# Reordering the tail of the MoE expert pipeline: the last expert's gate marks and their transpose are done one step earlier, and the PSUM banks of the split last down-projection are swapped

A Trainium2 kernel in raw Bass, reviewed for correctness before it was run.

## The reference

~~~python
import math
import jax, jax.numpy as jnp
from jax import lax
import numpy as np
D_MODEL = 1024
BATCH = 1
SEQ = 256
DEPTH = 1
DEC_BATCH = 8
DEC_SEQ = 1
PAST_LEN = 2048
PAGE_SIZE = 128
MIX_W = D_MODEL
CONV_W = MIX_W // 2
CONV_GROUPS = 4
CONV_K = 3
RET_W = MIX_W // 2
RET_HEADS = 4
RET_HD = RET_W // RET_HEADS
RET_CHUNK = 128
ROPE_BASE = 10000.0
PROJ_W = 3 * CONV_W + 4 * RET_W
N_EXPERTS = 32
TOP_K = 4
D_FF = D_MODEL
SWIGLU_LIMIT = 7.0
SWIGLU_ALPHA = 1.702
EXPERT_BLOCK = 128
RMS_EPS = 1e-6
GN_EPS = 1e-5
kernel_name = "hymba_conv_retention_moe_step"
def rmsnorm(x, g):
    xf = x.astype(jnp.float32)
    y = xf * lax.rsqrt(jnp.mean(xf * xf, axis=-1, keepdims=True) + RMS_EPS)
    return (y * g.astype(jnp.float32)).astype(x.dtype)
def rotary(x, positions):
    half = x.shape[-1] // 2
    inv = ROPE_BASE ** (-jnp.arange(half, dtype=jnp.float32) / half)
    ang = positions.astype(jnp.float32)[:, None] * inv[None, :]
    cos, sin = jnp.cos(ang), jnp.sin(ang)
    x1, x2 = x[..., :half], x[..., half:]
    return jnp.concatenate([x1 * cos - x2 * sin, x1 * sin + x2 * cos], axis=-1)
def retention_chunk(S, q, k, v, log_gamma):
    c = q.shape[2]
    pos = jnp.arange(c, dtype=jnp.float32)
    diff = pos[:, None] - pos[None, :]
    causal = diff >= 0
    lg = log_gamma[:, None, None]
    decay = jnp.where(causal, jnp.exp(lg * jnp.where(causal, diff, 0.0)), 0.0)
    scores = jnp.einsum('bhqd,bhkd->bhqk', q, k) * decay[None]
    inner = jnp.einsum('bhqk,bhkd->bhqd', scores, v)
    xi = jnp.exp(log_gamma[:, None] * (pos[None, :] + 1.0))
    cross = jnp.einsum('bhqd,bhde->bhqe', q * xi[None, :, :, None], S)
    zeta = jnp.exp(log_gamma[:, None] * (c - 1.0 - pos[None, :]))
    S_new = jnp.exp(log_gamma * c)[None, :, None, None] * S + jnp.einsum(
        'bhkd,bhke->bhde', k * zeta[None, :, :, None], v)
    return S_new, inner + cross
def retention(q, k, v, S0, log_gamma):
    B, H, L, hd = q.shape
    c = min(RET_CHUNK, L)
    n = L // c
    def to_chunks(t):
        return t.reshape(B, H, n, c, hd).transpose(2, 0, 1, 3, 4)
    S, o = lax.scan(lambda s, qkv: retention_chunk(s, qkv[0], qkv[1], qkv[2], log_gamma),
                    S0, (to_chunks(q), to_chunks(k), to_chunks(v)))
    o = o.transpose(1, 2, 0, 3, 4).reshape(B, H, L, hd)
    return o, S
def token_mixer(xn, pos_offset, conv_state, ret_state, w_in, conv_w, ret_norm, w_out):
    B, L, _ = xn.shape
    proj = xn @ w_in
    cuts = [CONV_W, 2 * CONV_W, 3 * CONV_W, 3 * CONV_W + RET_W,
            3 * CONV_W + 2 * RET_W, 3 * CONV_W + 3 * RET_W]
    xc, gb, gc, q, k, v, g = jnp.split(proj, cuts, axis=-1)
    u = gc * xc
    buf = jnp.concatenate([conv_state.astype(u.dtype), u], axis=1)
    conv_out = sum(conv_w[j] * buf[:, j:j + L] for j in range(CONV_K))
    a_out = gb * conv_out
    new_conv = buf[:, L:]
    positions = pos_offset + jnp.arange(L, dtype=jnp.int32)
    def heads(t):
        return t.astype(jnp.float32).reshape(B, L, RET_HEADS, RET_HD).transpose(0, 2, 1, 3)
    qh = rotary(heads(q), positions)
    kh = rotary(heads(k), positions) * (RET_HD ** -0.5)
    vh = heads(v)
    log_gamma = jnp.log(1.0 - 2.0 ** (-5.0 - jnp.arange(RET_HEADS, dtype=jnp.float32)))
    o, new_ret = retention(qh, kh, vh, ret_state.astype(jnp.float32), log_gamma)
    mu = jnp.mean(o, axis=-1, keepdims=True)
    var = jnp.mean((o - mu) ** 2, axis=-1, keepdims=True)
    o = (o - mu) * lax.rsqrt(var + GN_EPS)
    o = o * ret_norm.astype(jnp.float32).reshape(RET_HEADS, RET_HD)[None, :, None, :]
    o = o.transpose(0, 2, 1, 3).reshape(B, L, RET_W).astype(xn.dtype)
    r_out = jax.nn.silu(g) * o
    y = jnp.concatenate([a_out, r_out], axis=-1) @ w_out
    return y, new_conv, new_ret
def moe(xn, w_router, b_router, w_up, b_up, w_down, b_down):
    Bt, L, D = xn.shape
    x = xn.reshape(-1, D)
    T = x.shape[0]
    logits = (x @ w_router + b_router).astype(jnp.float32)
    top_vals, top_idx = lax.top_k(logits, TOP_K)
    gates = jax.nn.softmax(top_vals, axis=-1).astype(x.dtype)
    N = T * TOP_K
    flat_e = top_idx.reshape(-1).astype(jnp.int32)
    order = jnp.argsort(flat_e).astype(jnp.int32)
    sorted_e = flat_e[order]
    counts = jnp.bincount(flat_e, length=N_EXPERTS).astype(jnp.int32)
    padded = (counts + EXPERT_BLOCK - 1) // EXPERT_BLOCK * EXPERT_BLOCK
    start = jnp.cumsum(counts) - counts
    pend = jnp.cumsum(padded)
    pstart = pend - padded
    dest = pstart[sorted_e] + (jnp.arange(N, dtype=jnp.int32) - start[sorted_e])
    n_blocks = -(-N // EXPERT_BLOCK) + N_EXPERTS
    R = n_blocks * EXPERT_BLOCK
    row_token = jnp.full((R,), T, jnp.int32).at[dest].set(order // TOP_K)
    x_pad = jnp.concatenate([x, jnp.zeros((1, D), x.dtype)], axis=0)
    x_rows = x_pad[row_token].reshape(n_blocks, EXPERT_BLOCK, D)
    block_e = jnp.clip(jnp.searchsorted(pend, jnp.arange(n_blocks, dtype=jnp.int32) * EXPERT_BLOCK,
                                        side='right'), 0, N_EXPERTS - 1)
    def expert_block(args):
        xb, e = args
        h = xb @ w_up[e] + b_up[e]
        h_glu = jnp.minimum(h[:, :D_FF], SWIGLU_LIMIT)
        h_lin = jnp.clip(h[:, D_FF:], -SWIGLU_LIMIT, SWIGLU_LIMIT)
        act = h_glu * jax.nn.sigmoid(SWIGLU_ALPHA * h_glu) * (h_lin + 1.0)
        return act @ w_down[e] + b_down[e]
    y_rows = lax.map(expert_block, (x_rows, block_e)).reshape(R, D)
    dest_of_assign = jnp.zeros((N,), jnp.int32).at[order].set(dest)
    y_assign = y_rows[dest_of_assign].reshape(T, TOP_K, D)
    y = jnp.einsum('tk,tkd->td', gates, y_assign)
    return y.reshape(Bt, L, D)
def decoder_layer(x, pos_offset, conv_state, ret_state, norm_mix, w_in, conv_w, ret_norm,
                  w_out, norm_ffn, w_router, b_router, w_up, b_up, w_down, b_down):
    mix, new_conv, new_ret = token_mixer(rmsnorm(x, norm_mix), pos_offset, conv_state, ret_state,
                                         w_in, conv_w, ret_norm, w_out)
    h = x + mix
    h = h + moe(rmsnorm(h, norm_ffn), w_router, b_router, w_up, b_up, w_down, b_down)
    return h, new_conv, new_ret
def setup_inputs(seed: int = 0) -> dict:
    key = jax.random.key(seed)
    ks = jax.random.split(key, 20)
    f32 = jnp.float32
    nrm = lambda k, s, sc: jax.random.normal(k, s, f32) * sc
    return {
        "x_prompt": nrm(ks[0], (BATCH, SEQ, D_MODEL), 1.0),
        "x_sample": nrm(ks[1], (DEC_BATCH, DEC_SEQ, D_MODEL), 1.0),
        "state_conv": nrm(ks[2], (DEPTH, DEC_BATCH, CONV_K - 1, CONV_W), 1.0),
        "state_ret": nrm(ks[3], (DEPTH, DEC_BATCH, RET_HEADS, RET_HD, RET_HD), 0.5),
        "norm_mix": 1.0 + nrm(ks[4], (DEPTH, D_MODEL), 0.02),
        "w_in": nrm(ks[5], (DEPTH, D_MODEL, PROJ_W), D_MODEL ** -0.5),
        "conv_w": nrm(ks[6], (DEPTH, CONV_K, CONV_W), CONV_K ** -0.5),
        "ret_norm": 1.0 + nrm(ks[7], (DEPTH, RET_W), 0.02),
        "w_out": nrm(ks[8], (DEPTH, MIX_W, D_MODEL), MIX_W ** -0.5),
        "norm_ffn": 1.0 + nrm(ks[9], (DEPTH, D_MODEL), 0.02),
        "w_router": nrm(ks[10], (DEPTH, D_MODEL, N_EXPERTS), D_MODEL ** -0.5),
        "b_router": nrm(ks[11], (DEPTH, N_EXPERTS), 0.01),
        "w_up": nrm(ks[12], (DEPTH, N_EXPERTS, D_MODEL, 2 * D_FF), D_MODEL ** -0.5),
        "b_up": nrm(ks[13], (DEPTH, N_EXPERTS, 2 * D_FF), 0.01),
        "w_down": nrm(ks[14], (DEPTH, N_EXPERTS, D_FF, D_MODEL), D_FF ** -0.5),
        "b_down": nrm(ks[15], (DEPTH, N_EXPERTS, D_MODEL), 0.01),
        "norm_final": 1.0 + nrm(ks[16], (D_MODEL,), 0.02),
    }
def reference(x_prompt, x_sample, state_conv, state_ret, norm_mix, w_in, conv_w, ret_norm,
              w_out, norm_ffn, w_router, b_router, w_up, b_up, w_down, b_down, norm_final):
    hp, hs = x_prompt, x_sample
    conv_p, ret_p, conv_s, ret_s = [], [], [], []
    for l in range(DEPTH):
        params = (norm_mix[l], w_in[l], conv_w[l], ret_norm[l], w_out[l], norm_ffn[l],
                  w_router[l], b_router[l], w_up[l], b_up[l], w_down[l], b_down[l])
        zero_conv = jnp.zeros((hp.shape[0], CONV_K - 1, CONV_W), hp.dtype)
        zero_ret = jnp.zeros((hp.shape[0], RET_HEADS, RET_HD, RET_HD), jnp.float32)
        hp, cp, rp = decoder_layer(hp, 0, zero_conv, zero_ret, *params)
        hs, cs, rs = decoder_layer(hs, PAST_LEN, state_conv[l], state_ret[l], *params)
        conv_p.append(cp); ret_p.append(rp); conv_s.append(cs); ret_s.append(rs)
    y_prompt = rmsnorm(hp, norm_final)
    y_sample = rmsnorm(hs, norm_final)
    return (y_prompt, y_sample, jnp.stack(conv_p), jnp.stack(ret_p), jnp.stack(conv_s), jnp.stack(ret_s))
_drawn_inputs = setup_inputs
def setup_inputs(seed=0):
    import zlib
    import numpy as np
    out = dict(_drawn_inputs(seed))
    spreads = {}
    factors = {'ret_norm': 4.154, 'b_router': 2.799, 'b_up': 8.0, 'b_down': 22.117, 'norm_final': 8.176}
    for name, (base, spread) in spreads.items():
        noise = np.random.default_rng([zlib.crc32(name.encode()), seed]).standard_normal(out[name].shape)
        drawn = base * np.exp(spread * noise) if base else spread * noise
        out[name] = __import__('jax').numpy.asarray(drawn.astype(out[name].dtype))
    for name, factor in factors.items():
        out[name] = (out[name] * factor).astype(out[name].dtype)
    return out
~~~

## The kernel before

This version passed the check below.

Parts that the change does not touch are left out, as marked.

~~~python
from contextlib import ExitStack
import concourse.bass as bass
from concourse import mybir
F32 = mybir.dt.float32
BF16 = mybir.dt.bfloat16
I32 = mybir.dt.int32
U32 = mybir.dt.uint32
ALU = mybir.AluOpType
ACT = mybir.ActivationFunctionType
AX = mybir.AxisListType
P = 128
D = 1024
SEQ = 256
NS = 8
T = SEQ + NS
CT = 3
CONV_W = 512
HEADS = 4
HD = 128
CHUNK = 128
PROJ = 7 * 512
E = 32
TOP = 4
FF = 1024
KT = D // P
CAP = 64
OVER = -(-T // CAP)
LIMIT = 7.0
ALPHA = 1.702
RMS_EPS = 1e-6
GN_EPS = 1e-5
W = 256
UC = 4
DC = 2
CPR = UC + DC
FIRST = CPR
RING = 9
HALVES = 10
PAIRED = (6, 28)
LAST = E * CPR
TOK = [(0, 128), (128, 128), (256, NS)]
FIRST_IN = (2, 0, 1)
XC, GB, GC, Q, K, V, G = range(7)
ORDER = [K, Q, V, GC, XC, G, GB]
def hybrid_layer(nc, x_prompt, x_sample, state_conv, state_ret, norm_mix, w_in, conv_w, ret_norm, w_out,
# ... lines 46 to 54 left out
    with ExitStack() as top:
        def make(ctx):
            def sb(name, shape, dt=F32):
                return ctx.enter_context(nc.sbuf_tensor(name, shape, dt))
            return sb
        def sem(name):
            return top.enter_context(nc.semaphore(name))
# ... lines 62 to 83 left out
        bank = top.enter_context(nc.psum_tensor("bank", [P, 8, 512], F32))
# ... lines 85 to 124 left out
        with ExitStack() as ph:
# ... lines 126 to 170 left out
            UPPER, MEAN, ONES, DECAY = 0, 1, 2, 3
            HTS, COUNT, BUP = 4, 7, (7, 2)
            PART, LOGIT, RANK = (1, 1, 1), (0, 0, 7), (4, 4, 5)
# ... lines 174 to 263 left out
            ONEH = CT * TOP * E
# ... lines 265 to 267 left out
            BU = (64, 96)
# ... lines 269 to 276 left out
            XT = [[bank[:, 4 + 2 * c + half, :].rearrange("p (k t) -> p k t", k=4) for half in range(2)] for c in range(2)]
# ... lines 278 to 305 left out
            spread_copied = sem("spread_copied")
            h_copied = sem("h_copied")
            ht_psum = sem("ht_psum")
            biased = sem("biased")
            clamped = sem("clamped")
            lin_ready = sem("lin_ready")
            lin_used = sem("lin_used")
            sig_ready = sem("sig_ready")
            act_ready = sem("act_ready")
            y_copied = sem("y_copied")
            comb_psum = sem("comb_psum")
            comb_added = sem("comb_added")
            ranks_moved = sem("ranks_moved")
            pe_passed = sem("pe_passed")
            dve_passed = sem("dve_passed")
            gt_psum = sem("gt_psum")
            gt_ready = sem("gt_ready")
            late_in = sem("late_in")
            bias_psum = sem("bias_psum")
            bias_added = sem("bias_added")
            last_in = [sem(f"last_in{p}") for p in range(2)]
            fin_part = sem("fin_part")
            fin_eps = sem("fin_eps")
            weighed_again = sem("weighed_again")
            fin_redone = sem("fin_redone")
            fin_weighted = sem("fin_weighted")
            fin_rows = sem("fin_rows")
            fin_scale = sem("fin_scale")
            fin_chain = sem("fin_chain")
            fin_ssq = sem("fin_ssq")
            fin_ready = sem("fin_ready")
            stored = sem("stored")
            counted = sem("counted")
            gates_ready = sem("gates_ready")
            block = ph.enter_context(nc.Block())
            w_in_v = w_in[0].rearrange("(k p) n -> p k n", p=P)
            def mix_src(j):
                at = ORDER[j // 2] * 512 + j % 2 * W
                return w_in_v[:, :, at:at + W]
            def out_src(i):
                n, late = i // 2, i % 2
                rows = slice(0, 4 * P) if late else slice(4 * P, 8 * P)
                return w_out[0, rows, n * 512:(n + 1) * 512].rearrange("(k p) w -> p k w", p=P)
            def store_states(sp):
                sp.wait_ge(s2_ready, 1)
                sp.dma_start(ret_prompt[0, 0].rearrange("h d e -> d h e"), state1).then_inc(state1_out, 16)
                sp.wait_ge(snew, 1)
                sp.dma_start(ret_sample[0].rearrange("b h (x d) e -> (b h x) d e", x=4), state).then_inc(state_out, 16)
                sp.wait_ge(ncv_rows, 1)
                sp.dma_start(conv_prompt[0, 0], nc_rows[0:2, :]).then_inc(out_done, 16)
                sp.dma_start(conv_sample[0, :, 1, :], nc_rows[2:2 + NS, :]).then_inc(out_done, 16)
            H, Y, X, HT, C = 0, 2, 3, 4, 6
            YL, CL = (Y, H), (C, HT)
            SUMS = CT * (E + 1)
            BIAS = 20
            FOLD = 26
            def ring(s):
                r = s % RING
                return ring_a[:, r, :] if r < FIRST else ring_b[:, r - FIRST, :]
            def ups_done(n):
                return place["u", n, UC - 1] + 1 if isinstance(n, int) else LAST + UC + (n - E) * CPR
            def downs_done(n):
                return place["d", n, DC - 1] + 1 if isinstance(n, int) else LAST + CPR + (n - E) * CPR
            def landings(r):
                return 16 * seen[r]
            def greatest_load(eng):
                eng.wait_ge(counted, 1)
                return eng.value_load(most[0:1, 0:1], min_val=0, max_val=T)
            def each_overflow(eng, greatest, body, at_round=None, after=None):
                k = eng.alloc_register(f"rounds_{eng.engine.name}")
                eng.reg_mov(k, 0)
                with eng.If(greatest > CAP):
                    with eng.Fori(1, OVER) as r:
                        if at_round is not None:
                            at_round(r)
                        with eng.Fori(0, E) as e:
                            count = eng.value_load(counts[0:1, bass.ds(e, 1)], min_val=0, max_val=T)
                            with eng.If(count > r * CAP):
                                body(e, eng.snap(k, min_val=0, max_val=E * OVER))
                                eng.reg_add(k, k, 1)
                    if after is not None:
                        after(eng.snap(k, min_val=0, max_val=E * OVER))
                return eng.snap(k, min_val=0, max_val=E * OVER)
            @block.sync
            def _(sp):
                sp.dma_start(x_tok[:, 0, :], x_prompt[0, 0:P]).then_inc(x_in[0], 16)
                sp.dma_start(x_tok[:, 1, :], x_prompt[0, P:SEQ]).then_inc(x_in[1], 16)
                sp.dma_start(rows[8:12, :], ret_norm.rearrange("a (k p) -> (a k) p", p=P)).then_inc(rows_in, 16)
                sp.dma_start(rows[12:24, :], conv_w[0].rearrange("j (m p) -> (j m) p", p=P)).then_inc(rows_in, 16)
                sp.dma_start(rows[24:88, :], state_conv[0].rearrange("b j (m p) -> (b j m) p", p=P)).then_inc(rows_in, 16)
                sp.dma_start(rows[88:96, :], norm_ffn.rearrange("a (k p) -> (a k) p", p=P)).then_inc(rows_in, 16)
                sp.dma_start(g_pairs, norm_ffn[0].rearrange("(c n) -> c n", c=4)).then_inc(rows_in, 16)
                sp.dma_start(g_fours, norm_ffn[0].rearrange("(c n) -> c n", c=2)).then_inc(rows_in, 16)
                sp.dma_start(w_ring[:, 0], mix_src(0)).then_inc(win[0], 16)
                sp.dma_start(square[:], c_square[:, 1:8, :]).then_inc(const_in, 16)
                sp.dma_start(rope[:], c_rope).then_inc(const_in, 16)
                sp.dma_start(xi[:], c_xi[:, 0:HEADS, :]).then_inc(const_in, 16)
                sp.dma_start(zeta[:], c_xi[:, HEADS, 0:HEADS]).then_inc(const_in, 16)
                sp.dma_start(route[:], c_route).then_inc(const_in, 16)
                sp.dma_start(w_ring[:, 1], mix_src(1)).then_inc(win[1], 16)
                sp.dma_start(slots[:], c_slots).then_inc(slots_in, 16)
                sp.dma_start(state, state_ret[0].rearrange("b h (x d) e -> (b h x) d e", x=4)).then_inc(state_in, 16)
                sp.dma_start(w_rt[:], w_router[0].rearrange("(k p) e -> p k e", p=P)).then_inc(misc_in, 16)
                sp.dma_start(b_rt[:], b_router.partition_broadcast(P)[:, 0, :]).then_inc(misc_in, 16)
                for half, p0 in enumerate(BU):
# ... lines 411 to 537 left out
            def _(pe):
# ... lines 539 to 816 left out
                def turn_x(n):
# ... lines 818 to 820 left out
                    mm.then_inc(xt_psum, 1)
                def turn_marks(n, gathered):
                    pe.wait_ge(marks_gated, n + 1)
                    pe.wait_ge(xs_ready, gathered)
# ... lines 825 to 837 left out
                def turn_h(n):
# ... lines 839 to 841 left out
                    for j in range(KT):
                        mm = pe.transpose(bank[:, HT + j // 4, j % 4 * P:(j % 4 + 1) * P], h_rows[:, j * P:(j + 1) * P],
                                          ident[:])
                    mm.then_inc(ht_psum, 1)
# ... lines 846 to 854 left out
                def combine(n, c):
                    t0, m = TOK[c]
                    at_bank = C
                    if isinstance(n, int) and n == E - 2:
                        at_bank = CL[c % 2]
                        pe.wait_ge(comb_added, CT * (E - 2) + max(c - 1, 0))
                        if c == 0:
                            pe.wait_ge(y_copied, n + 1)
                            pe.wait_ge(spread_copied, n + 1)
                    elif isinstance(n, int):
                        if n + c:
                            pe.wait_ge(comb_added, CT * n + c)
                        if c == 0:
                            if n == 0:
                                pe.wait_ge(gt_ready, 1)
                            elif n - 1 in range(BIAS - 2, BIAS - 2 + CT):
                                pe.wait_ge(bias_added, n - BIAS + 2)
                            pe.wait_ge(y_copied, n + 1)
                            pe.wait_ge(spread_copied, n + 1)
                    else:
                        pe.wait_ge(comb_added, CT + CT * n + c)
                        if c == 0:
                            pe.wait_ge(y_copied, n + 2)
                            pe.wait_ge(spread_copied, n + 1)
                        pe.sem_inc(pe_passed, 1)
# ... lines 880 to 898 left out
                def down_last(p, j, src):
                    for half in range(2):
                        mm = pe.matmul(bank[half * CAP:(half + 1) * CAP, YL[p], 0:256], av_last[:, j, :],
                                       src[:, j * 512 + half * 256:j * 512 + (half + 1) * 256],
                                       start=(j == 0), stop=(j == KT - 1))
                    return mm
                def combine_last(p, c):
# ... lines 906 to 908 left out
                    if c == 0:
                        pe.wait_ge(y_copied, E + p)
                        pe.wait_ge(spread_copied, E)
                    for half in range(2):
                        at = slice(half * CAP, (half + 1) * CAP)
                        mm = pe.matmul(bank[0:m, CL[i % 2] + half, 0:256], spread[at, (E - 1) % 2, t0:t0 + m],
                                       y_rows[at, p * 256:(p + 1) * 256], start=True, stop=True)
                    mm.then_inc(comb_psum, 1)
                def bias(c):
                    t0, m = TOK[c]
                    pe.wait_ge(gt_ready, 1)
                    pe.wait_ge(late_in, 16)
                    pe.wait_ge(comb_added, CT * (BIAS + c - 1))
                    for half in range(2):
                        mm = pe.matmul(bank[0:m, C + half, :], gt[:, t0:t0 + m], b_down_sb[:, half * 512:(half + 1) * 512],
                                       start=True, stop=True)
                    mm.then_inc(bias_psum, 1)
                def await_half(s, half):
                    halved = RING - 1 <= s < RING + HALVES
                    if half == 0 and halved:
                        pe.wait_ge(half_in[s - RING + 1], 16)
                    if half == halved and s - 1 not in pairs:
                        r, count = signal[s]
                        pe.wait_ge(landed[r], count)
                def ups(n):
                    if n:
                        pe.wait_ge(xs_ready, n + 1)
                        pe.wait_ge(h_copied, 2 * n)
                    else:
                        pe.wait_ge(first_half, 4)
                    for j in range(KT):
                        if n == 0 and j == 2:
                            pe.wait_ge(xs_ready, 1)
                        s = place["u", n, j // 2]
                        await_half(s, j % 2)
                        mm = up(n, j, part(s, j))
                        if j % 2:
                            mm.then_inc(mm_done, 1)
                        elif s < HALVES:
                            mm.then_inc(half_used, 1)
                        if j == 0 and n == 1:
                            turn_h(0)
                        if j == 0 and n == 0:
                            pe.wait_ge(xg_copied, 1)
                            turn_first(1).then_inc(xt_psum, 1)
                        if j == 1 and n == 0:
                            turn_bias(range(8, 2 * FF // P)).then_inc(bu_psum, 1)
                        if j == (1 if n else 4) and n < E - 1:
                            gather(n + 1)
                        if j == (3 if n else 6) and n < E - 1:
                            turn_x(n + 1)
                        if j == 5 and n > 0:
                            turn_marks(n - 1, min(n + 2, E))
                        if j == 6 and n == 0:
                            pe.wait_ge(bu_ready, 2)
                            for i, c in enumerate((0, 2, 1)):
                                mm = pe.matmul(bank[:, COUNT, 0:E], square[:, ONES, :], mask[:, c, :],
                                               start=(i == 0), stop=(i == CT - 1))
                            mm.then_inc(rank_psum, 1)
                            pe.wait_ge(gates_ready, 1)
                            for c, (t0, m) in enumerate(TOK):
                                mm = pe.transpose(bank[0:E, C, t0:t0 + m], gates[0:m, c, :], ident[0:m, 0:m])
                            mm.then_inc(gt_psum, 1)
                        at = (0, 1, 3) if n == E - 1 else (2, 4, 6)
                        if j in at and n > 1:
                            combine(n - 2, at.index(j))
                def downs(n):
                    pe.wait_ge(act_ready, n + 1)
                    if n:
                        pe.wait_ge(y_copied, n)
                    for i in range(KT // 2):
                        s = place["d", n, i // 2]
                        await_half(s, i % 2)
                        mm = down(i, part(s, i))
                        if i % 2:
                            mm.then_inc(mm_done, 1)
                        elif s < HALVES:
                            mm.then_inc(half_used, 1)
                        if i == 0 and n + 1 in range(BIAS, BIAS + CT):
                            bias(n + 1 - BIAS)
                        if i == 0 and n < E - 1:
                            turn_h(n + 1)
                def downs_last():
                    pe.wait_ge(act_ready, E)
                    pe.wait_ge(y_copied, E - 1)
                    for p in range(2):
                        s = place["d", E - 1, p]
                        r, count = signal[s]
                        pe.wait_ge(landed[r], count)
                        for j in range(KT):
                            if j == KT // 2:
                                pe.wait_ge(last_in[p], 16)
                            mm = down_last(p, j, ring(s))
                            if j == KT - 1:
                                mm.then_inc(mm_done, 1)
                            if p == 0 and j in (1, 3, 5):
                                combine(E - 2, j // 2)
                            if p == 0 and j == 4:
                                turn_marks(E - 1, E)
                            if p == 1 and j in (1, 4):
                                combine_last(0, j // 4)
                    combine_last(0, 2)
                    for c in range(CT):
                        combine_last(1, c)
                ups(0)
                ups(1)
                downs(0)
                for n in range(2, E):
                    ups(n)
                    downs(n - 1)
                downs_last()
                def overflow(e, k):
                    n = k + E
                    gather(n)
                    turn_x(n)
                    turn_marks(n, n + 1)
                    pe.wait_ge(h_copied, 2 * n)
                    for j in range(UC):
                        pe.wait_ge(landed[j], k * 16 + landings(j) + 16)
                        up(n, 2 * j, part(j, 0))
                        up(n, 2 * j + 1, part(j, 1)).then_inc(mm_done, 1)
                    turn_h(n)
                    pe.wait_ge(act_ready, n + 1)
                    for i in range(DC):
                        pe.wait_ge(landed[UC + i], k * 16 + landings(UC + i) + 16)
                        down(2 * i, part(UC + i, 0))
                        down(2 * i + 1, part(UC + i, 1)).then_inc(mm_done, 1)
                    for c in range(CT):
                        combine(n, c)
                each_overflow(pe, greatest_load(pe), overflow)
            @block.scalar
            def _(act):
                act.dma_start(x_tok[0:NS, 2, :], x_sample.rearrange("b s d -> (b s) d")).then_inc(x_in[2], 16)
                act.dma_start(ident[:], c_square[:, 0, :]).then_inc(ident_in, 16)
                act.dma_start(rows[0:8, :], norm_mix.rearrange("a (k p) -> (a k) p", p=P)).then_inc(norm_in, 16)
                for i, c in enumerate(FIRST_IN):
                    n = TOK[c][1]
                    act.wait_ge(x_in[c], 16)
                    if i:
                        act.wait_ge(ssq_done, i)
                    nc.scalar.activation(junk[0:n], x_tok[0:n, c, :].rearrange("p (a b) -> p a b", a=4), ACT.Square,
                                         scale=D ** -0.5, accum_out=small[0:n, c:c + 1]).then_inc(ssq_done, 1)
                act.wait_ge(norm_psum, 1)
                nc.scalar.activation(vec[:, 0:8], bank[:, 2, 0:8], ACT.Copy).then_inc(norm_ready, 1)
                act.wait_ge(norm_ready, 1)
                for half in range(2):
                    act.wait_ge(xt_psum1, 3 + half)
                    for k in range(4 * half, 4 * half + 4):
                        ins = nc.scalar.activation(xnt[:, k, 0:P], XT[0][half][:, k % 4, :], ACT.Copy, scale=vec[:, k:k + 1])
                    ins.then_inc(xt_act, 1)
                def out(j, dst, fn=ACT.Copy):
# ... lines 1060 to 1177 left out
                def gather_out(n):
                    act.wait_ge(xg_psum, n + 1)
                    if not (isinstance(n, int) and n == 0):
                        act.wait_ge(xt_psum, n)
                    nc.scalar.activation(xg[:], bank[:, X, :], ACT.Copy).then_inc(xg_copied, 1)
                def spread_out(n):
                    act.wait_ge(spread_psum, n + 1)
                    if not (isinstance(n, int) and n < 2):
                        act.wait_ge(comb_psum, CT * (n - 1) if isinstance(n, int) else CT + CT * n)
                    nc.scalar.activation(spread[:, n % 2 if isinstance(n, int) else 0, 0:T], bank[:, X, 0:T],
                                         ACT.Copy).then_inc(spread_copied, 1)
                def h_out(n):
                    act.wait_ge(mm_done, ups_done(n))
                    if not (isinstance(n, int) and n == 0):
                        act.wait_ge(ht_psum, n)
                    for b in range(2):
                        nc.scalar.activation(h_rows.rearrange("p (k b q) -> p b k q", k=KT, b=2)[:, b],
                                             bank[:, H + b, :].rearrange("p (k q) -> p k q", k=KT),
                                             ACT.Copy).then_inc(h_copied, 1)
                def sigmoid(n):
                    act.wait_ge(clamped, n + 1)
                    if not (isinstance(n, int) and n == 0):
                        act.wait_ge(act_ready, n)
                    nc.scalar.activation(sig[:], hb[:, 0], ACT.Sigmoid, scale=ALPHA).then_inc(sig_ready, 1)
                def y_out(n):
                    act.wait_ge(mm_done, downs_done(n))
                    if not (isinstance(n, int) and n == 0):
                        act.wait_ge(comb_psum, CT * n if isinstance(n, int) else CT + CT * n)
                    nc.scalar.activation(y_rows[:], bank[:, Y, :], ACT.Copy).then_inc(y_copied, 1)
                def y_out_last(p):
                    act.wait_ge(mm_done, place["d", E - 1, p] + 1)
                    if p == 0:
                        act.wait_ge(comb_psum, CT * (E - 1))
                    nc.scalar.activation(y_rows[:, p * 256:(p + 1) * 256], bank[:, YL[p], 0:256],
                                         ACT.Copy).then_inc(y_copied, 1)
                def square_part(p, c, done):
                    n = TOK[c][1]
                    nc.scalar.activation(sig[0:n].rearrange("p j s -> p (j s)"), h_tok[0:n, c, p * 512:(p + 1) * 512],
                                         ACT.Square, scale=D ** -0.5,
                                         accum_out=st[0:n, 3 * p + c:3 * p + c + 1]).then_inc(done, 1)
                for n in range(E):
                    if n >= 2:
                        y_out(n - 2)
                    if n >= 1:
                        sigmoid(n - 1)
                    if n < E - 1:
                        gather_out(n + 1)
                    if n == 0:
                        act.wait_ge(gt_psum, 1)
                        nc.scalar.activation(gt[:], bank[0:E, C, 0:T], ACT.Copy).then_inc(gt_ready, 1)
                    else:
                        spread_out(n - 1)
                    h_out(n)
                sigmoid(E - 1)
                y_out(E - 2)
                spread_out(E - 1)
                y_out_last(0)
                greatest = greatest_load(act)
                for c in range(CT):
                    if c == CT - 1:
                        y_out_last(1)
                    act.wait_ge(comb_added, CT * (E - 1) + c + 1)
                    if c:
                        act.wait_ge(fin_part, c)
                    square_part(0, c, fin_part)
                def overflow(e, k):
                    n = k + E
                    act.wait_ge(fin_weighted, CT)
                    gather_out(n)
                    spread_out(n)
                    h_out(n)
                    sigmoid(n)
                    y_out(n)
                def part_again(k):
                    for c in range(CT):
                        act.wait_ge(comb_added, k * CT + SUMS - CT + c + 1)
                        act.wait_ge(fin_part, CT)
                        if c:
                            act.wait_ge(fin_redone, c)
                        square_part(0, c, fin_redone)
                    act.wait_ge(fin_redone, CT)
                    act.wait_ge(weighed_again, 2)
                k = each_overflow(act, greatest, overflow, after=part_again)
                act.wait_ge(fin_part, CT)
                for c in range(CT):
                    act.wait_ge(comb_added, k * CT + SUMS - CT + c + 1)
                    if c:
                        act.wait_ge(fin_ssq, c)
                    square_part(1, c, fin_ssq)
                for c in range(CT):
                    n = TOK[c][1]
                    act.wait_ge(fin_scale, min(c, 1) + 1)
                    act.wait_ge(fin_weighted, c + 1)
                    nc.scalar.activation(h_tok[0:n, c, 0:512], weighted[c], ACT.Copy,
                                         scale=st[0:n, 6 + c:7 + c]).then_inc(fin_rows, 1)
            @block.vector
            def _(dve):
                chain = [0]
                def link(ins):
                    chain[0] += 1
                    ins.then_inc(v_chain, 1)
                    dve.wait_ge(v_chain, chain[0])
                tt, ts, stt = nc.vector.tensor_tensor, nc.vector.tensor_scalar, nc.vector.scalar_tensor_tensor
                nc.vector.memset(small[:, 6:14], 0.0).then_inc(eps_ready, 1)
                nc.vector.memset(small[:, 14:15], GN_EPS).then_inc(eps_ready, 1)
                for i, c in enumerate(FIRST_IN):
                    n = TOK[c][1]
                    dve.wait_ge(scale_ready, i + 1)
# ... lines 1286 to 1488 left out
                def mark(n, e):
                    dve.wait_ge(xg_psum, n)
                    tt(pick_b[:], slots[:, 0:CAP].rearrange("p (a s) -> p a s", a=1).broadcast_to([P, CT, CAP]),
                       rankm[:, :, e].broadcast_to([P, CT, CAP]), ALU.is_equal).then_inc(pick_ready, 1)
                def mark_gates(n, e):
                    if not (isinstance(n, int) and n == 0):
                        dve.wait_ge(spread_psum, n)
# ... lines 1496 to 1508 left out
                def bias_clamp(n, e):
# ... lines 1510 to 1514 left out
                    tt(hb[:].rearrange("p h j s -> p j h s"),
                       bank[:, HT:HT + 2, :].rearrange("p a (j h s) -> p (a j) h s", h=2, s=CAP),
                       bias_up[:, e, :, :].rearrange("p a h j -> p j h a").broadcast_to([P, KT, 2, CAP]),
                       ALU.add).then_inc(biased, 1)
# ... lines 1519 to 1521 left out
                def activate(n, used, out=av):
                    dve.wait_ge(clamped, n + 1)
                    dve.wait_ge(lin_ready, n + 1)
                    stt(out=hb[:, 1], in0=hb[:, 1], scalar=1.0, in1=hb[:, 0],
                        op0=ALU.add, op1=ALU.mult).then_inc(lin_used, 1)
                    dve.wait_ge(lin_used, n + 1)
                    dve.wait_ge(sig_ready, n + 1)
                    if used is not None:
                        dve.wait_ge(mm_done, used)
                    tt(out[:], sig[:], hb[:, 1], ALU.mult).then_inc(act_ready, 1)
                def add(q, c, b=C):
                    t0, m = TOK[c]
                    dve.wait_ge(comb_psum, q + 1)
                    if not (isinstance(q, int) and q < CT):
                        dve.wait_ge(comb_added, q - CT + 1)
                    if isinstance(q, int) and q == CT * (BIAS - 1 + c) + c:
                        dve.wait_ge(bias_added, c + 1)
                    if c == 2 and isinstance(q, int) and q < CT * FOLD:
                        tt(sums, sums, bank[:, b:b + 2, 0:P], ALU.add).then_inc(comb_added, 1)
                        return
                    rows = h_tok[0:m, c, :].rearrange("p (a b) -> p a b", a=2)
                    tt(rows, rows, bank[0:m, b:b + 2, :], ALU.add).then_inc(comb_added, 1)
                def add_bias(c):
                    t0, m = TOK[c]
                    dve.wait_ge(bias_psum, c + 1)
                    dve.wait_ge(comb_added, CT * (BIAS + c - 2) + c + 1)
                    rows = h_tok[0:m, c, :].rearrange("p (a b) -> p a b", a=2)
                    tt(rows, rows, bank[0:m, C:C + 2, :], ALU.add).then_inc(bias_added, 1)
                nc.vector.memset(st[:], 0.0)
                def x_out_first(p):
                    return tt(xs[:, 0].rearrange("p (h j) s -> p j h s", h=2)[:, 2 * p:2 * p + 2],
                              bank[:, C1[p], 0:W].rearrange("p (j h s) -> p j h s", j=2, h=2),
                              vec[:, 96:104].rearrange("p (h j a) -> p j h a", h=2, a=1)[:, 2 * p:2 * p + 2]
                              .broadcast_to([P, 2, 2, CAP]), ALU.mult)
                dve.wait_ge(first_half, 3)
                x_out_first(0).then_inc(first_half, 1)
                dve.wait_ge(xt_psum, 1)
                x_out_first(1).then_inc(xs_ready, 1)
                mark(1, at(1))
                remainder(2, xn2, rest2)
                third_piece(1, rest1)
                third_piece(2, rest2)
                for n in range(E):
                    if n >= 1:
                        bias_clamp(n - 1, at(n - 1))
                    if 1 <= n < E - 1:
                        mark(n + 1, at(n + 1))
                    if n == 0:
                        gate_tables()
                    if n >= 1:
                        activate(n - 1, None if n < 2 else downs_done(n - 2))
                        mark_gates(n - 1, at(n - 1))
                    if n >= 2:
                        add(CT * (n - 2), 0)
                    if n < E - 1:
                        x_out(n + 1)
                    if n == 0:
                        loads()
                        nc.vector.memset(sums, 0.0)
                        nc.vector.memset(spread[:, :, T:SEQ + 32], 0.0).then_inc(v_chain, 1)
                        chain[0] += 1
                        dve.wait_ge(v_chain, chain[0])
                    if n >= 2:
                        add(CT * (n - 2) + 1, 1)
                        add(CT * (n - 2) + 2, 2)
                    if n in range(BIAS, BIAS + CT):
                        add_bias(n - BIAS)
                bias_clamp(E - 1, at(E - 1))
                activate(E - 1, None, av_last)
                mark_gates(E - 1, at(E - 1))
                greatest = greatest_load(dve)
                for c in range(CT):
                    add(CT * (E - 2) + c, c, CL[c % 2])
                def add_last(p, c):
                    m = TOK[c][1]
                    i = CT * p + c
                    dve.wait_ge(comb_psum, CT * (E - 1) + i + 1)
                    dve.wait_ge(comb_added, CT * (E - 2) + c + 1)
                    rows = h_tok[0:m, c, p * 512:(p + 1) * 512].rearrange("p (a b) -> p a b", a=2)
                    b = CL[(i + 1) % 2]
                    tt(rows, rows, bank[0:m, b:b + 2, 0:256], ALU.add).then_inc(comb_added, 1)
                def weigh(c):
                    m = TOK[c][1]
                    return tt(weighted[c], h_tok[0:m, c, 0:512], g_fin[0:m, 0:512], ALU.mult)
                for c in range(CT):
                    add_last(0, c)
                for c in range(CT):
                    add_last(1, c)
                    if c == 1:
                        dve.wait_ge(fin_part, CT)
                        ts(st[:, 0:CT], st[:, 0:CT], RMS_EPS, None, ALU.add).then_inc(fin_eps, 1)
                def next_ranks(r):
                    ts(rankm[:], rankm[:], -float(CAP), None, ALU.add).then_inc(ranks_moved, 1)
                    dve.wait_ge(ranks_moved, r)
                    dve.sem_inc(dve_passed, 1)
                def overflow(e, k):
                    n = k + E
                    mark(n, at(e))
                    mark_gates(n, at(e))
                    x_out(n)
                    bias_clamp(n, at(e))
                    activate(n, None)
                    for c in range(CT):
                        add(CT + CT * n + c, c)
                def weigh_again(k):
                    dve.wait_ge(comb_added, k * CT + SUMS)
                    dve.wait_ge(fin_weighted, CT)
                    for c in range(CT):
                        ins = weigh(c)
                    ins.then_inc(weighed_again, 1)
                    dve.wait_ge(weighed_again, 1)
                    dve.wait_ge(fin_redone, CT)
                    ts(st[:, 0:CT], st[:, 0:CT], RMS_EPS, None, ALU.add).then_inc(weighed_again, 1)
                each_overflow(dve, greatest, overflow, next_ranks, weigh_again)
                for c, (t0, n) in enumerate(TOK):
                    dve.wait_ge(fin_scale, min(c, 1) + 1)
                    stt(out=h_tok[0:n, c, 512:D], in0=h_tok[0:n, c, 512:D], scalar=st[0:n, 6 + c:7 + c],
                        in1=g_fin[0:n, 512:D], op0=ALU.mult, op1=ALU.mult).then_inc(fin_ready, 1)
def shape_constants():
    import numpy as np
    f = np.float32
    sq = np.zeros((P, 8, P), f)
# ... lines 1644 to 1669 left out
    slots = np.tile(np.arange(P, dtype=f) % CAP + 1, (P, 1))
    gammas = [(float(np.exp(lg[h])), float(np.exp(lg[h] * f(CHUNK)))) for h in range(HEADS)]
    return {"c_square": sq, "c_rope": rope, "c_xi": xi, "c_route": route, "c_slots": slots}, gammas
_INS = ["x_prompt", "x_sample", "state_conv", "state_ret", "norm_mix", "w_in", "conv_w", "ret_norm", "w_out",
        "norm_ffn", "w_router", "b_router", "w_up", "b_up", "w_down", "b_down", "norm_final"]
_OUTS = [(1, SEQ, D), (NS, 1, D), (1, 1, 2, CONV_W), (1, 1, HEADS, HD, HD), (1, NS, 2, CONV_W),
         (1, NS, HEADS, HD, HD)]
def build(nc, inputs):
# ... lines 1678 to 1680 left out
    for name, a in [(n, inputs[n]) for n in _INS] + list(consts.items()):
        a = np.ascontiguousarray(a)
        arrays[f"in_{name}"] = a
        args.append(nc.dram_tensor(f"in_{name}", a.shape, mybir.dt.from_np(a.dtype), kind="ExternalInput").ap())
    outs = [nc.dram_tensor(f"out_{i}", shape, F32, kind="ExternalOutput").ap() for i, shape in enumerate(_OUTS)]
# ... lines 1686 to 1695 left out
~~~

## The change

The change shortens the tail after the last expert's up-projection. The gated marks of expert `E - 1` are built, transposed and copied to `spread` during `ups(E - 1)`, so `downs_last` no longer carries that work. The first half of the last down-projection goes to bank `H`, which is free once the activation exists. Tensor can therefore start it without waiting for the copy of the previous expert's output out of bank `Y`.

~~~diff
--- before.py
+++ after.py
@@ -354,9 +354,9 @@
                 sp.wait_ge(ncv_rows, 1)
                 sp.dma_start(conv_prompt[0, 0], nc_rows[0:2, :]).then_inc(out_done, 16)
                 sp.dma_start(conv_sample[0, :, 1, :], nc_rows[2:2 + NS, :]).then_inc(out_done, 16)
             H, Y, X, HT, C = 0, 2, 3, 4, 6
-            YL, CL = (Y, H), (C, HT)
+            YL, CL = (H, Y), (C, HT)
             SUMS = CT * (E + 1)
             BIAS = 20
             FOLD = 26
             def ring(s):
@@ -958,8 +958,10 @@
                         if j == (3 if n else 6) and n < E - 1:
                             turn_x(n + 1)
                         if j == 5 and n > 0:
                             turn_marks(n - 1, min(n + 2, E))
+                        if j == 7 and n == E - 1:
+                            turn_marks(n, E)
                         if j == 6 and n == 0:
                             pe.wait_ge(bu_ready, 2)
                             for i, c in enumerate((0, 2, 1)):
                                 mm = pe.matmul(bank[:, COUNT, 0:E], square[:, ONES, :], mask[:, c, :],
@@ -989,9 +991,8 @@
                         if i == 0 and n < E - 1:
                             turn_h(n + 1)
                 def downs_last():
                     pe.wait_ge(act_ready, E)
-                    pe.wait_ge(y_copied, E - 1)
                     for p in range(2):
                         s = place["d", E - 1, p]
                         r, count = signal[s]
                         pe.wait_ge(landed[r], count)
@@ -1002,10 +1003,8 @@
                             if j == KT - 1:
                                 mm.then_inc(mm_done, 1)
                             if p == 0 and j in (1, 3, 5):
                                 combine(E - 2, j // 2)
-                            if p == 0 and j == 4:
-                                turn_marks(E - 1, E)
                             if p == 1 and j in (1, 4):
                                 combine_last(0, j // 4)
                     combine_last(0, 2)
                     for c in range(CT):
@@ -1226,12 +1225,13 @@
                         act.wait_ge(gt_psum, 1)
                         nc.scalar.activation(gt[:], bank[0:E, C, 0:T], ACT.Copy).then_inc(gt_ready, 1)
                     else:
                         spread_out(n - 1)
+                    if n == E - 1:
+                        spread_out(n)
                     h_out(n)
                 sigmoid(E - 1)
                 y_out(E - 2)
-                spread_out(E - 1)
                 y_out_last(0)
                 greatest = greatest_load(act)
                 for c in range(CT):
                     if c == CT - 1:
@@ -1570,8 +1570,10 @@
                         gate_tables()
                     if n >= 1:
                         activate(n - 1, None if n < 2 else downs_done(n - 2))
                         mark_gates(n - 1, at(n - 1))
+                    if n == E - 1:
+                        mark_gates(n, at(n))
                     if n >= 2:
                         add(CT * (n - 2), 0)
                     if n < E - 1:
                         x_out(n + 1)
@@ -1587,9 +1589,8 @@
                     if n in range(BIAS, BIAS + CT):
                         add_bias(n - BIAS)
                 bias_clamp(E - 1, at(E - 1))
                 activate(E - 1, None, av_last)
-                mark_gates(E - 1, at(E - 1))
                 greatest = greatest_load(dve)
                 for c in range(CT):
                     add(CT * (E - 2) + c, c, CL[c % 2])
                 def add_last(p, c):
~~~

## The check

The check is the build for the chip, then a run in the instruction-level simulator with its race detector on. The run must end, and the outputs must be finite and agree with the reference within bounds. The ways it can end:

A. it passes
B. a data race: two accesses to the same memory (SBUF, PSUM or DRAM) that nothing orders, a PSUM bank conflict among them
C. a semaphore race: a wait that different increments can meet, or an increment or clear that is not ordered with a wait and can change what the wait sees
D. deadlock or hang: instructions wait on each other for ever, whether the build finds the cycle, the simulator stops, or the run times out
E. NaN or inf turns up in an output or on the way
F. wrong values: finite, but they differ from the reference by more than the check allows
G. a read of memory that was never written or still holds another tile's data, or an access out of bounds
H. the build refuses the kernel: no space, an operand or instruction that the hardware rules do not allow, or a check of the builder such as low-precision accumulation
I. the chip stops the program with an error

## The review, before the run

Numbers used: `E` = 32 and `CT` = 3, with banks H = 0–1, Y = 2, X = 3, HT = 4–5 and C = 6–7.

**Bank swap `YL = (H, Y)`.**
- Half 0 now writes bank 0. Its last reader is `h_out(31)`. `act_ready` 32 follows `bias_clamp(31)`, which needs `turn_h(31)`, and that needs the copied `h_rows`. Safe.
- Half 1 writes bank 2, last read by `y_out(30)`. The deleted wait on `y_copied` `E - 1` is still met in half 0: `combine(E - 2, 0)` runs at j = 1 with `pe.wait_ge(y_copied, n + 1)`, which is 31. Safe.
- `y_out_last` and `down_last` both index `YL`, so producer and consumer agree.

**`spread` slots.** `spread_out(31)` writes slot 1 after `comb_psum` reaches `CT * (n - 1)` = 90. By then `combine(29, *)`, the last reader of slot 1, is done. Safe.

**Scalar order.** `spread_out(31)` now precedes `h_out(31)`. Tensor issues `turn_marks(31)` inside `ups(31)`, before anything that waits for `h_out(31)`. This creates no cycle by itself.

**Vector order in trip n = 31.** The trip now runs `bias_clamp(30)`, `activate(30)`, `mark_gates(30)`, `mark_gates(31)`, then `add(87, 0)`, `add(88, 1)`, `add(89, 2)`.
- `mark_gates(31)` opens with `dve.wait_ge(spread_psum, n)`, so it needs `spread_psum` >= 31.
- Each `turn_marks` adds one, as the wait `spread_psum, n + 1` in `spread_out` implies. `turn_marks(29)` in `ups(30)` brings the count to 30.
- The 31st increment comes from `turn_marks(30)`, which `ups(31)` issues at `j == 5`.

**Tensor order in `ups(31)`.** For the last expert `at = (0, 1, 3)`, so all three `combine(29, c)` come before j = 5.
- j = 0: `combine(29, 0)` waits for `comb_added` >= 87. Vector trips 2 to 30 made 29 × 3 = 87 adds, so this passes.
- j = 1: `combine(29, 1)` waits through `pe.wait_ge(comb_added, CT * n + c)` for 87 + 1 = 88.
- The 88th increment is `add(87, 0)`, which Vector issues after `mark_gates(31)`.

This closes a cycle. Vector stands at `spread_psum` 30 and wants 31. Tensor stands at `comb_added` 87 and wants 88. The increment Vector needs lies behind Tensor's blocked wait at j = 1, and the increment Tensor needs lies behind Vector's blocked wait.

Each engine runs its own stream and meets the others only at semaphores, as the architecture page of the Trainium skill says, so nothing overtakes either wait. No input value enters the cycle. Scalar then stops in `spread_out(30)`.

The old order avoided this because `mark_gates(E - 1)` came after the loop, behind all three adds of that trip. Placing the early call after `add(CT * (n - 2) + 2, 2)` would break the cycle. All three `combine(29, c)` stand before j = 5, and the adds that they need then come ahead of the call.

**Bank X, a second suspicion.** `turn_marks(30)` at j = 5 and `turn_marks(31)` at j = 7 both write bank 3, and `spread_out(30)` on Scalar reads it in between.
- The old order had `combine(E - 2, 0)` waiting for `spread_copied` 31 before the second write.
- Now neither visible wait of `turn_marks` covers this. `marks_gated` 32 proves only that the first transposes finished (`spread_psum` 31), not that Scalar copied them.
- Unless the omitted body waits on `spread_copied`, this is a race of a Tensor write against a Scalar read. It lies after the point where the run stops.

**Other items.** Shapes, dtypes, alignment and the arithmetic of the marks are unchanged. No new buffer is read before it is written. The overflow path keeps its counts: there are still 32 `marks_gated`, `spread_psum` and `spread_copied` increments before it.

Least trust: the new `mark_gates(n, at(n))` ahead of `add(CT * (n - 2), 0)`, against `at = (0, 1, 3)` on Tensor.

Chances: A 3%, B 5%, C 1%, D 88%, E 0.5%, F 1%, G 0.5%, H 0.5%, I 0.5%.

Forecast: D.

## The result

The version deadlocked.

~~~text
DeadlockException: Deadlock detected!
simulate(): machine quiescent with 45 timeline(s) still parked — deadlock:
  core 0 I-4590: parked on DeviceAcquire { device: Engine { engine: PE, component: WAIT_STAGE }, role: OTHER, parts: DeviceParts { mask: 65535, mode: 0 } }
  core 0 I-4590: parked on SemWait { wait: SyncWait { sync_type: semaphore, id: 230, ant_name: Some("comb_added"), wait_mode: sem_ge_imm, wait_value: Some(88), wait_reg: None }, receive_overhead_ns: 29 }
  core 0 I-4591: parked on DeviceAcquire { device: Engine { engine: PE, component: WAIT_STAGE }, role: OTHER, parts: DeviceParts { mask: 65535, mode: 0 } }
  core 0 I-4593: parked on DeviceAcquire { device: Engine { engine: PE, component: WAIT_STAGE }, role: OTHER, parts: DeviceParts { mask: 65535, mode: 0 } }
  core 0 I-4594: parked on DeviceAcquire { device: Engine { engine: PE, component: WAIT_STAGE }, role: OTHER, parts: DeviceParts { mask: 65535, mode: 0 } }
  core 0 I-4595: parked on DeviceAcquire { device: Engine { engine: PE, component: WAIT_STAGE }, role: OTHER, parts: DeviceParts { mask: 65535, mode: 0 } }
  core 0 I-4596: parked on DeviceAcquire { device: Engine { engine: PE, component: WAIT_STAGE }, role: OTHER, parts: DeviceParts { mask: 65535, mode: 0 } }
  core 0 I-4597: parked on DeviceAcquire { device: Engine { engine: PE, component: WAIT_STAGE }, role: OTHER, parts: DeviceParts { mask: 65535, mode: 0 } }
  core 0 I-4598: parked on DeviceAcquire { device: Engine { engine: PE, component: WAIT_STAGE }, role: OTHER, parts: DeviceParts { mask: 65535, mode: 0 } }
  core 0 I-4599: parked on DeviceAcquire { device: Engine { engine: PE, component: ISSUE_QUEUE }, role: OTHER, parts: DeviceParts { mask: 65535, mode: 0 } }
  core 0 I-495: parked on SemWait { wait: SyncWait { sync_type: semaphore, id: 250, ant_name: Some("fin_ready"), wait_mode: sem_ge_imm, wait_value: Some(1), wait_reg: None }, receive_overhead_ns: 0 }
  core 0 I-542: parked on SemWait { wait: SyncWait { sync_type: semaphore, id: 230, ant_name: Some("comb_added"), wait_mode: sem_ge_imm, wait_value: Some(94), wait_reg: None }, receive_overhead_ns: 35 }
  core 0 I-544: parked on DeviceAcquire { device: Engine { engine: Pool, component: WAIT_STAGE }, role: OTHER, parts: DeviceParts { mask: 65535, mode: 0 } }
  core 0 I-546: parked on DeviceAcquire { device: Engine { engine: Pool, component: WAIT_STAGE }, role: OTHER, parts: DeviceParts { mask: 65535, mode: 0 } }
  core 0 I-548: parked on DeviceAcquire { device: Engine { engine: Pool, component: WAIT_STAGE }, role: OTHER, parts: DeviceParts { mask: 65535, mode: 0 } }
[cut]
~~~

## The repair

A later version passed the same check. Against the failing version:

~~~diff
--- before.py
+++ after.py
@@ -1565,35 +1565,34 @@
                     if n >= 1:
                         bias_clamp(n - 1, at(n - 1))
                     if 1 <= n < E - 1:
                         mark(n + 1, at(n + 1))
                     if n == 0:
                         gate_tables()
                     if n >= 1:
                         activate(n - 1, None if n < 2 else downs_done(n - 2))
                         mark_gates(n - 1, at(n - 1))
-                    if n == E - 1:
-                        mark_gates(n, at(n))
                     if n >= 2:
                         add(CT * (n - 2), 0)
                     if n < E - 1:
                         x_out(n + 1)
                     if n == 0:
                         loads()
                         nc.vector.memset(sums, 0.0)
                         nc.vector.memset(spread[:, :, T:SEQ + 32], 0.0).then_inc(v_chain, 1)
                         chain[0] += 1
                         dve.wait_ge(v_chain, chain[0])
                     if n >= 2:
                         add(CT * (n - 2) + 1, 1)
                         add(CT * (n - 2) + 2, 2)
                     if n in range(BIAS, BIAS + CT):
                         add_bias(n - BIAS)
+                mark_gates(E - 1, at(E - 1))
                 bias_clamp(E - 1, at(E - 1))
                 activate(E - 1, None, av_last)
                 greatest = greatest_load(dve)
                 for c in range(CT):
                     add(CT * (E - 2) + c, c, CL[c % 2])
                 def add_last(p, c):
                     m = TOK[c][1]
                     i = CT * p + c
                     dve.wait_ge(comb_psum, CT * (E - 1) + i + 1)
~~~

## Which parts matter

Each of these was run through the same check:

- only the part of the repair at lines 1574 to 1575 (from `if n == E - 1:`) of the failing version: deadlocked, as before
- only the part of the repair at lines 1591 to 1591 (from `bias_clamp(E - 1, at(E - 1))`) of the failing version: deadlocked, as before

## Why

**The fault.** These two lines, placed in the Vector loop, cause it:

`if n == E - 1:` / `mark_gates(n, at(n))`

They stand ahead of `add(CT * (n - 2), 0)`. With `E` = 32 they act only in the last trip, n = 31.

**Code order on Vector, trip 31.** The order is `mark_gates(30)`, then the new `mark_gates(31)`, then `add(87, 0)`, `add(88, 1)` and `add(89, 2)`. `mark_gates(31)` opens with `dve.wait_ge(spread_psum, n)`, which asks for 31.

**Code order on Tensor, `ups(31)`.** Here `at = (0, 1, 3)`. So `combine(29, 0)` comes at j = 0, `combine(29, 1)` at j = 1, `combine(29, 2)` at j = 3 and `turn_marks(30)` only at j = 5.

**The arithmetic.**
- Vector trips 2 to 30 are 29 trips of three adds, so `comb_added` stands at 87. That passes `combine(29, 0)`.
- `combine(29, 1)` takes `pe.wait_ge(comb_added, CT * n + c)`, which is 3 × 29 + 1 = 88.
- The 88th increment is `add(87, 0)`, behind `mark_gates(31)` on Vector.
- `turn_marks(29)`, in `ups(30)`, is the 30th increment of `spread_psum`. The 31st is `turn_marks(30)`, behind `combine(29, 1)` on Tensor.

Tensor waits for an add that Vector holds behind its own wait. Vector waits for a transpose that Tensor holds behind its own.

The message shows the Tensor side: I-4590 is parked at the PE wait stage and on `comb_added` with `wait_value: Some(88)`. Among the waits printed in the Tensor code, only `combine(29, 1)` asks for 88. The later PE instructions parked on `WAIT_STAGE` queue behind it. The waits for `comb_added` 94 and `fin_ready` 1 belong to the tail and are victims. The Vector wait is not in the printed part of the message; it follows from the code.

**The repair.** It moves the call: the early pair goes away, and `mark_gates(E - 1, at(E - 1))` is added after the loop, before `bias_clamp(E - 1, at(E - 1))`. The three adds of trip 31 then come first. Tensor passes j = 1 and j = 3 and reaches `turn_marks(30)`, and `spread_psum` becomes 31. Vector's marks follow, and then `turn_marks(31)` at j = 7. This is a cure, since the cycle itself is gone.

**Both halves are needed, as the runs of parts show.**
- Removing only lines 1574 to 1575 deadlocked. No call is left that makes the marks of expert 31, so `pe.wait_ge(marks_gated, n + 1)` in `turn_marks(31)` asks for a 32nd increment that never comes.
- Adding only the call at 1591 deadlocked. The early call is still there, and so is the first cycle.

The reasons given for the two results are read from the code; the messages of those runs are not printed.

The place of the new call has a second bound. `bias_clamp(31)` needs the transposed `h_rows` of `turn_h(31)`, which `downs(30)` issues after all of `ups(31)`, including `turn_marks(31)`. By that reading, leaving the call in its old place after `activate(E - 1, None, av_last)` would close another cycle (not run).

**Not involved.** The swap `YL, CL = (H, Y), (C, HT)`, the deleted `y_copied` wait, the Tensor move to j = 7 and the earlier `spread_out(n)` all stay in the version that passed.

**Not settled.** The printed code does not show which line orders `spread_out(30)`'s read of bank X before the writes of `turn_marks(31)`. The repaired version passed with the race detector on, so the check finds no fault there.

## On a chip

A chip would hang too, and in every run, because no input value enters the cycle and neither engine can get past its wait. This rests on the code and on the Trainium skill's "Debugging Trainium Hangs", which names an unsatisfiable set of semaphore waits as a cause of kernel hangs; no run on a chip is shown.

## The review in hindsight

The review was right, and the step that decided it was putting both streams of the last trip in order and counting to the exact value: "Tensor stands at `comb_added` 87 and wants 88." The tool printed that same semaphore and value on PE. Its suggested place, after `add(CT * (n - 2) + 2, 2)`, is in trip 31 the same place in Vector's order as the one the repair uses.

Two points were not closed. The bank X suspicion was left open, with the words "Unless the omitted body waits on `spread_copied`, this is a race". The repaired version keeps both `turn_marks` calls at j = 5 and j = 7 and passed with the race detector on, so that suspicion was not a fault the check finds. The review marked it as resting on lines left out and did not forecast it as the outcome.

It also gave only the lower bound for the moved call. It did not say that the call must precede `bias_clamp(E - 1, at(E - 1))` as well, although its own note that `bias_clamp(31)` needs `turn_h(31)` points that way.

## What to carry to other kernels

When a step is moved earlier on one engine, list what it now stands in front of on that engine, and check whether the producer of its wait needs any of those increments first. Do this with the real counts of the trip where the move takes effect, since last trips often have their own schedule, as `at = (0, 1, 3)` does here. A moved call can have a bound on each side. Dropping a call without placing it again can also hang an engine that waits for its increments.
